# A change to a kernel

A Trainium2 kernel in Tile. Each change is traced through the code before it is run; then its result is given, and at the end why.

## The inputs

From the reference program:

~~~python
D_MODEL = 1024
BATCH = 1
SEQ = 512
DEPTH = 2
GRID_W = 64
CTX_LEN = 256
N_MIXERS = 4
GROUP_WIDTH = D_MODEL // N_MIXERS
HEAD_DIM = 64
A_HEADS = GROUP_WIDTH // HEAD_DIM
A_KV_HEADS = A_HEADS // 2
WINDOW = 128
BLK = 128
B_HEADS = GROUP_WIDTH // HEAD_DIM
B_QK_DIM = HEAD_DIM // 2
C_HEADS = GROUP_WIDTH // HEAD_DIM
RET_CHUNK = 128
D_HEADS = GROUP_WIDTH // HEAD_DIM
NA_ROWS = 8
NA_COLS = 16
NA_QCB = 16
NA_KCB = 2 * NA_QCB
D_FF = 4 * D_MODEL
ROPE_BASE = 10000.0
EPS = 1e-6
NEG_INF = -1e30
IN_WIDTHS = (A_HEADS * HEAD_DIM, A_KV_HEADS * HEAD_DIM, A_KV_HEADS * HEAD_DIM,
             2 * B_HEADS * B_QK_DIM, 2 * B_HEADS * B_QK_DIM, B_HEADS * HEAD_DIM,
             C_HEADS * HEAD_DIM, C_HEADS * HEAD_DIM, C_HEADS * HEAD_DIM, C_HEADS * HEAD_DIM,
             D_HEADS * HEAD_DIM, D_HEADS * HEAD_DIM, D_HEADS * HEAD_DIM)
IN_WIDTH = sum(IN_WIDTHS)
kernel_name = 'hybrid_parallel_heads_dit_block'
~~~

The reference program's inputs, by name, type and shape:

~~~text
x: float32 [1, 512, 1024]
c: float32 [1, 1024]
ctx: float32 [1, 256, 1024]
c_ctx: float32 [1024]
w_mod: float32 [2, 1024, 6144]
b_mod: float32 [2, 6144]
norm1_g: float32 [2, 1024]
norm2_g: float32 [2, 1024]
w_in: float32 [2, 1024, 3072]
w_out: float32 [2, 1024, 1024]
a_qnorm_g: float32 [2, 64]
a_knorm_g: float32 [2, 64]
a_sink: float32 [2, 4]
b_qnorm_g: float32 [2, 32]
b_knorm_g: float32 [2, 32]
b_lambda_q1: float32 [2, 32]
b_lambda_k1: float32 [2, 32]
b_lambda_q2: float32 [2, 32]
b_lambda_k2: float32 [2, 32]
b_subln_g: float32 [2, 64]
c_decay_fwd: float32 [2, 4]
c_decay_bwd: float32 [2, 4]
c_gn_g: float32 [2, 64]
d_qnorm_g: float32 [2, 64]
d_knorm_g: float32 [2, 64]
d_rpb: float32 [2, 4, 15, 31]
w_mlp1: float32 [2, 1024, 4096]
w_mlp2: float32 [2, 4096, 1024]
~~~

## The kernel

This version passes the check below.

~~~python
import math
from contextlib import ExitStack
import numpy as np
import concourse.bass as bass
import concourse.tile as tile
from concourse import mybir
from concourse._compat import with_exitstack
F32 = mybir.dt.float32
F32R = mybir.dt.float32r
AF = mybir.ActivationFunctionType
OP = mybir.AluOpType
PSUM = bass.MemoryType.PSUM
D = 1024
NX = 512
NC_ = 256
NT = NX + NC_
DEPTH = 2
DFF = 4096
EPS = 1e-6
NEG = -1e30
KC = 8
SRC_COLS = {'a_q': 0, 'a_k': 256, 'a_v': 384, 'b_q': 512, 'b_k': 768, 'b_v': 1024,
            'c_q': 1280, 'c_k': 1536, 'c_v': 1792, 'c_g': 2048, 'd_q': 2304, 'd_k': 2560, 'd_v': 2816}
def in_tiles():
    t = []
    def add(name, base, cols):
        t.append((name, [SRC_COLS[base] + c for c in cols]))
    r64 = list(range(64))
    for r in range(2):
        add(f'aq{r}', 'a_q', [r * 64 + c for c in r64] + [(2 + r) * 64 + c for c in r64])
    add('ak', 'a_k', range(128))
    add('av', 'a_v', range(128))
    for g, parts in (('b', 'qkv'), ('c', 'qkvg'), ('d', 'qkv')):
        for u in range(2):
            for p in parts:
                add(f'{g}{p}{u}', f'{g}_{p}', range(u * 128, u * 128 + 128))
    return t
TILES = in_tiles()
TIDX = {n: i for i, (n, _) in enumerate(TILES)}
COLS = ['n1'] * 8 + ['n2'] * 8 + ['bm'] * 48 + ['aq', 'aqp', 'ak', 'akp', 'bq', 'bqp', 'bk', 'bkp', 'bs', 'cg', 'dq', 'dk']
CB = {'n1': 0, 'n2': 8, 'bm': 16}
for _i, _n in enumerate(COLS[64:]):
    CB[_n] = 64 + _i
NCOL = len(COLS)
LEAD = 0.25
MMB = 3
PTB = 2
PSB = 2
ZQ = 4
U3 = 21
WB = 4
BOOST = 100
def weave(units, ins, ats, cost_in, cost_at, tail, lead, boost):
    n = len(units)
    ready = {}
    def fill_stream():
        for i, (x, u) in enumerate(units):
            g = ins[x](u)
            done = 0
            try:
                while True:
                    done += next(g)
                    yield i + min(done / cost_in[x], 0.99)
            except StopIteration as e:
                ready[i] = e.value
            yield i + 1.0
        if tail is not None:
            done = 0
            for c in tail:
                done += c
                yield n + done / 30e3
        while True:
            yield 1e9
    fs = fill_stream()
    pos = 0.0
    for i, (x, u) in enumerate(units):
        while i not in ready:
            pos = next(fs)
        done = 0
        g = ats[x](u, *ready[i])
        while True:
            with boost():
                c = next(g, None)
            if c is None:
                break
            done += c
            goal = i + 1 + min(done / cost_at[x], 1.0) + lead
            while pos < goal:
                pos = next(fs)
    if tail is not None:
        for _ in tail:
            pass
@with_exitstack
def body(ctx: ExitStack, tc, A):
    nc = tc.nc
    V, S, G, T, SY = nc.vector, nc.scalar, nc.gpsimd, nc.tensor, nc.sync
    cons = ctx.enter_context(tc.tile_pool(name="cons", bufs=1))
    main = ctx.enter_context(tc.tile_pool(name="main", bufs=1))
    wp = ctx.enter_context(tc.tile_pool(name="wp", bufs=2))
    pp = ctx.enter_context(tc.tile_pool(name="pp", bufs=1, space=PSUM))
    dr = ctx.enter_context(tc.tile_pool(name="dr", bufs=1, space=bass.MemoryType.DRAM))
    cnt = [0]
    def nm(p):
        cnt[0] += 1
        return f"{p}{cnt[0]}"
    def psmm():
        return pp.tile([128, 512], F32, name=nm("mm"), tag="mm", bufs=MMB)
    def pst():
        return pp.tile([128, 512], F32, name=nm("pt"), tag="pt", bufs=PTB)
    def pso():
        return pp.tile([128, 512], F32, name=nm("po"), tag="po", bufs=1)
    def pss():
        return pp.tile([128, 512], F32, name=nm("ps"), tag="ps", bufs=PSB)
    S.preload_act_table_set("natural_log_exp_and_others")
    ident = cons.tile([128, 128], F32, name="ident")
    SY.dma_start(out=ident, in_=A['ident'])
    gcols = {}
    for G, w in ((1, D), (2, 64), (4, 32)):
        t = cons.tile([128, G], F32, name=f"gcol{G}")
        V.memset(t, 0.0)
        for i in range(G):
            V.memset(t[128 // G * i:128 // G * (i + 1), i:i + 1], 1.0 / w)
        gcols[G] = t
    zcol = cons.tile([128, 1], F32, name="zcol")
    V.memset(zcol, 0.0)
    epsc = cons.tile([128, 1], F32, name="epsc")
    V.memset(epsc, EPS)
    colc = cons.tile([128, 2, NCOL], F32, name="colc")
    SY.dma_start(out=colc, in_=A['cols'])
    cc = cons.tile([128, 2, 8], F32, name="cc")
    SY.dma_start(out=cc, in_=A['cc'])
    rowb = cons.tile([128, 2, 12 + 128], F32, name="rowb")
    SY.dma_start(out=rowb, in_=A['rowb'])
    ce = cons.tile([128, 2, 8], F32, name="ce")
    S.activation(ce, cc, AF.Exp, scale=-1.0)
    V.tensor_scalar(ce, ce, 1.0, None, op0=OP.add)
    V.reciprocal(ce, ce)
    sil = cons.tile([128, 8, 2], F32, name="sil")
    V.tensor_tensor(sil.rearrange("p k v -> p v k"), ce, cc, op=OP.mult)
    sel2 = cons.tile([128, 2, 2], F32, name="sel2")
    V.memset(sel2, 0.0)
    for v in range(2):
        V.memset(sel2[:, v, v:v + 1], 1.0)
    def rstd(ps, sq, n, G):
        J = n // 128
        st = ps[0][0][:, 0:J * G]
        for j in range(J):
            T.matmul(st[:, G * j:G * j + G], lhsT=sq[:, 128 * j:128 * j + 128], rhs=gcols[G], start=True, stop=True)
        e3 = cons.tile([128, 32], F32, name=nm("e3"), tag="rs", bufs=4)[:, 0:J * G]
        e4 = cons.tile([128, 32], F32, name=nm("e4"), tag="rs", bufs=4)[:, 0:J * G]
        S.activation(e3, st, AF.Ln, bias=epsc)
        S.activation(e3, e3, AF.Exp, scale=-0.5)
        V.scalar_tensor_tensor(e4, st, EPS, e3, op0=OP.add, op1=OP.mult)
        V.tensor_tensor(e4, e4, e3, op=OP.mult)
        V.scalar_tensor_tensor(e4, e4, -3.0, e3, op0=OP.add, op1=OP.mult)
        S.activation(sq[:, 0:n].rearrange("p (c r) -> p c r", r=128 // G), e4.unsqueeze(2).to_broadcast([128, J * G, 128 // G]), AF.Copy)
        for ap, s, l in ps:
            for j in range(l // 128):
                T.transpose(ap[:, 128 * j:128 * j + 128], sq[:, s + 128 * j:s + 128 * j + 128], ident)
    def split(src, hi, lo):
        S.activation(hi, src, AF.Copy)
        V.tensor_tensor(lo, src, hi.bitcast(F32), op=OP.subtract)
    def wload(src):
        res = []
        for c in range(0, 1024, 512):
            r = wp.tile([128, 512], F32, name=nm("wr"), tag="wr", bufs=3)
            SY.dma_start(out=r, in_=src[:, c:c + 512])
            hi = wp.tile([128, 512], F32R, name=nm("wh"), tag="wh", bufs=WB)
            lo = wp.tile([128, 512], F32R, name=nm("wl"), tag="wl", bufs=WB)
            split(r, hi, lo)
            res.append((hi.rearrange("p (k m) -> p k m", m=128), lo.rearrange("p (k m) -> p k m", m=128)))
        return res
    xd = None
    def halves(n):
        r = [(0, 512)]
        if n > 512:
            r.append((512, n - 512))
        return r
    def drain(g):
        try:
            while True:
                next(g)
        except StopIteration as e:
            return e.value
    def gemm(w, act, n):
        outs = [(psmm()[:, :l], s, l) for s, l in halves(n)]
        for p, s, l in outs:
            for hf, (whi, wlo) in enumerate(w):
                for k in range(4):
                    ah, al = act[4 * hf + k]
                    T.matmul(p, lhsT=whi[:, k], rhs=ah[:, s:s + l], start=(hf + k == 0), stop=False)
                    T.matmul(p, lhsT=whi[:, k], rhs=al[:, s:s + l], start=False, stop=False)
                    T.matmul(p, lhsT=wlo[:, k], rhs=ah[:, s:s + l], start=False, stop=(4 * hf + k == 7))
                    if k % 2 == 1:
                        yield 6 * l * 0.43
        return outs
    def u3(p):
        return main.tile([128, 768], F32, name=nm(p), tag="u3", bufs=U3)
    def u3r(p):
        return main.tile([128, 768], F32R, name=nm(p), tag="u3", bufs=U3)
    def zq(pool):
        return pool.tile([128, 768], F32, name=nm("zq"), tag="zq", bufs=ZQ)
    def zm(pool):
        return pool.tile([128, 768], F32, name=nm("zm"), tag="zm", bufs=2)
    def mod_cols(L, modc, row, c0, n):
        p2 = pst()
        for j in range(n):
            T.transpose(p2[:, 2 * j:2 * j + 2], row[:, 128 * j:128 * j + 128], ident[0:2, 0:2])
        V.tensor_tensor(modc[:, c0:c0 + n, :], p2[:, 0:2 * n].rearrange("p (j v) -> p j v", v=2),
                        colc[:, L, 16 + c0:16 + c0 + n].unsqueeze(2).to_broadcast([128, n, 2]), op=OP.add)
    def mods_first(modc):
        for nb in range(8):
            p = psmm()
            for a, l in ((0, 768), (768, 768), (1536, 512)):
                r = main.tile([128, 768], F32, name=nm("w0"), tag="h", bufs=16)
                SY.dma_start(out=r[:, :l], in_=A['wmod0'][nb, :, a:a + l])
                for j in range(l // 256):
                    k = a // 256 + j
                    T.matmul(p[0:2, 0:256], lhsT=sil[:, k, :], rhs=r[:, 256 * j:256 * j + 256], start=(k == 0), stop=(k == 7))
            row = wp.tile([2, 512], F32, name=nm("mrow"), tag="wr", bufs=3)
            S.activation(row[:, 0:256], p[0:2, 0:256], AF.Copy)
            mod_cols(0, modc, row, 2 * nb, 2)
    def mods_pe(L, modc, blocks):
        for nb in blocks:
            p = psmm()
            for k in range(8):
                r = wp.tile([128, 512], F32, name=nm("wr"), tag="wr", bufs=3)
                SY.dma_start(out=r, in_=A['wmod'][L, nb, k // 2][:, 512 * (k % 2):512 * (k % 2) + 512])
                T.matmul(p[0:2, :], lhsT=sil[:, k, :], rhs=r, start=(k == 0), stop=(k == 7))
                yield 858
            row = wp.tile([2, 512], F32, name=nm("mrow"), tag="wr", bufs=3)
            S.activation(row, p[0:2, :], AF.Copy)
            mod_cols(L, modc, row, 4 * nb, 4)
            yield 500
    def mods_dve(L, modc, blocks, pool):
        for nb in blocks:
            acc = pool.tile([128, 2, 512], F32, name=nm("acc"), tag="acc", bufs=2)
            for kk in range(4):
                r = pool.tile([128, 1024], F32, name=nm("wm"), tag="wm", bufs=2)
                SY.dma_start(out=r, in_=A['wmod'][L, nb, kk])
                r2 = r.rearrange("p (k m) -> p k m", m=512)
                for j in range(2):
                    k = 2 * kk + j
                    for v in range(2):
                        if k == 0:
                            V.tensor_scalar(acc[:, v], r2[:, j], sil[:, k, v:v + 1], None, op0=OP.mult)
                        else:
                            V.scalar_tensor_tensor(acc[:, v], r2[:, j], sil[:, k, v:v + 1], acc[:, v], op0=OP.mult, op1=OP.add)
                if kk < 3:
                    yield 0
            p = pst()
            for v in range(2):
                T.matmul(p[0:2, :], lhsT=sel2[:, v, :], rhs=acc[:, v], start=(v == 0), stop=(v == 1))
            row = wp.tile([2, 512], F32, name=nm("mrow"), tag="wr", bufs=3)
            S.activation(row, p[0:2, :], AF.Copy)
            mod_cols(L, modc, row, 4 * nb, 4)
            yield 0
    def sqacc(pool, acc, xk, n, first):
        if first:
            S.activation(acc[:, :n], xk, AF.Square)
        else:
            sq = zq(pool)
            S.activation(sq[:, :n], xk, AF.Square)
            V.tensor_tensor(acc[:, :n], acc[:, :n], sq[:, :n], op=OP.add)
    def nacc():
        return main.tile([128, 768], F32, name=nm("nacc"), tag="nacc", bufs=1)
    def norm(pool, acc, xt, n, gcol, modc, base):
        ps = [(pss()[:, :l], s, l) for s, l in halves(n)]
        rstd(ps, acc, n, 1)
        y = zm(pool)
        for p, s, l in ps:
            S.activation(y[:, s:s + l], p, AF.Copy)
        gs = cons.tile([128, 8, 2], F32, name=nm("gs"), tag="gs", bufs=2)
        V.tensor_scalar(gs, modc[:, base + 8:base + 16, :], 1.0, -0.5, op0=OP.add, op1=OP.mult)
        V.tensor_tensor(gs, gs, gcol.unsqueeze(2).to_broadcast([128, 8, 2]), op=OP.mult)
        h = []
        for k in range(KC):
            u = zq(pool)
            V.tensor_tensor(u[:, :n], xt(k)[:, :n], y[:, :n], op=OP.mult)
            for v, (s, l) in enumerate(halves(n)):
                V.tensor_scalar(u[:, s:s + l], u[:, s:s + l], gs[:, k, v:v + 1], modc[:, base + k, v:v + 1],
                                op0=OP.mult, op1=OP.add)
            hh = main.tile([128, 768], F32R, name=nm("hh"), tag="h", bufs=16)
            hl = main.tile([128, 768], F32R, name=nm("hl"), tag="h", bufs=16)
            split(u[:, :n], hh[:, :n], hl[:, :n])
            h.append((hh, hl))
        return h
    prev_x = None
    modcs = [cons.tile([128, 48, 2], F32, name=f"modc{L}") for L in range(DEPTH)]
    for L in range(DEPTH):
        last = L == DEPTH - 1
        nq = NX if last else NT
        lam_init = 0.8 - 0.6 * math.exp(-0.3 * L)
        cl = colc[:, L, :]
        rb = rowb[:, L, :]
        modc = modcs[L]
        att = ExitStack()
        ap_ = att.enter_context(tc.tile_pool(name=f"att{L}", bufs=1))
        if prev_x is None:
            xts = []
            for c in range(8):
                t = u3("x")
                SY.dma_start(out=t, in_=A['xT'][:, c, :])
                xts.append(t)
            xsrc = A['xT']
            mods_first(modc)
        else:
            xts = prev_x
            xsrc = xd
        if prev_x is None:
            acc1 = nacc()
            for k in range(KC):
                sqacc(ap_, acc1, xts[k], NT, k == 0)
        h = norm(ap_, acc1, lambda k: xts[k], NT, cl[:, 0:8], modc, 0)
        def col(n):
            return cl[:, CB[n]:CB[n] + 1]
        gsc = cons.tile([128, 12], F32, name=nm("gsc"), tag="gsc", bufs=2)
        GI = {}
        for i, (n, f) in enumerate((('aq', -0.5 / 8), ('aqp', -0.5 / 8), ('ak', -0.5), ('akp', -0.5),
                                    ('bq', -0.5 * 32 ** -0.5), ('bqp', -0.5 * 32 ** -0.5), ('bk', -0.5), ('bkp', -0.5),
                                    ('bs', -0.5 * (1.0 - lam_init)), ('cg', -0.5), ('dq', -0.5 / 8), ('dk', -0.5))):
            V.tensor_scalar(gsc[:, i:i + 1], col(n), f, None, op0=OP.mult)
            GI[n] = gsc[:, i:i + 1]
        lt = cons.tile([128, 64], F32, name=nm("lt"), tag="lt", bufs=2)
        ls = cons.tile([128, 3], F32, name=nm("ls"), tag="ls", bufs=2)
        V.tensor_tensor(lt[:, 0:32], rb[:, 12:44], rb[:, 44:76], op=OP.mult)
        V.tensor_tensor(lt[:, 32:64], rb[:, 76:108], rb[:, 108:140], op=OP.mult)
        V.tensor_reduce(ls[:, 0:2], lt.rearrange("p (a b) -> p a b", b=32), axis=mybir.AxisListType.X, op=OP.add)
        S.activation(ls[:, 0:2], ls[:, 0:2], AF.Exp)
        V.tensor_scalar(ls[:, 2:3], ls[:, 0:1], ls[:, 1:2], lam_init, op0=OP.subtract, op1=OP.add)
        nlam = cons.tile([128, 1], F32, name=nm("nlam"), tag="nlam", bufs=2)
        V.tensor_scalar(nlam, ls[:, 2:3], -1.0, None, op0=OP.mult)
        lg = cons.tile([128, 8], F32, name=nm("lg"), tag="lg", bufs=2)
        lsg_emit(nc, cons, nm, rb[:, 4:12], lg)
        nlg = cons.tile([128, 8], F32, name=nm("nlg"), tag="nlg", bufs=2)
        V.tensor_scalar(nlg, lg, -1.0, None, op0=OP.mult)
        of = [None] * 8
        def oft(c):
            of[c] = u3("of")
            return of[c]
        def inproj(name, n):
            return (yield from gemm(wload(A['win'][L, TIDX[name]]), h, n))
        def perm(ap):
            return ap[:, 0:512].rearrange("p (b r c) -> p r b c", b=4, r=8, c=16)
        def nat(ap):
            return ap.rearrange("p (r b c) -> p r b c", b=4, r=8, c=16)
        def hltile(nn):
            return u3r(nn)
        def ropetab(kind, gc, gp):
            t = ap_.tile([128, 2, 512], F32, name=nm("rt"), tag="grp", bufs=3)
            SY.dma_start(out=t, in_=A['rope' + kind])
            V.tensor_scalar(t[:, 0], t[:, 0], gc, None, op0=OP.mult)
            V.tensor_scalar(t[:, 1], t[:, 1], gp, None, op0=OP.mult)
            return t
        def qk(name, n, G, tab=None, gc=None, mask=None, permute=False):
            ps = yield from inproj(name, n)
            sq, t = zq(ap_), zq(ap_)
            for p, s, l in ps:
                if permute and s == 0:
                    S.activation(perm(sq), nat(p), AF.Square)
                else:
                    S.activation(sq[:, s:s + l], p, AF.Square)
            for p, s, l in ps:
                if tab is not None and s == 0:
                    sh = zq(ap_)
                    V.stream_shuffle(sh[:, 0:512], p, mask)
                    V.tensor_tensor(t[:, 0:512], p, tab[:, 0], op=OP.mult)
                    V.tensor_tensor(sh[:, 0:512], sh[:, 0:512], tab[:, 1], op=OP.mult)
                    V.tensor_tensor(t[:, 0:512], t[:, 0:512], sh[:, 0:512], op=OP.add)
                elif permute and s == 0:
                    S.activation(perm(t), nat(p), AF.Copy, scale=gc)
                else:
                    S.activation(t[:, s:s + l], p, AF.Copy, scale=gc)
            yield 0
            rstd(ps, sq, n, G)
            yield n * 1.7
            for p, s, l in ps:
                V.tensor_tensor(t[:, s:s + l], t[:, s:s + l], p, op=OP.mult)
            hi, lo = hltile("qh"), hltile("ql")
            split(t[:, :n], hi[:, :n], lo[:, :n])
            yield 0
            return hi, lo
        def vt(name, permute=False):
            ps = yield from inproj(name, NT)
            raw = zq(ap_)
            for p, s, l in ps:
                if permute and s == 0:
                    S.activation(perm(raw), nat(p), AF.Copy)
                else:
                    S.activation(raw[:, s:s + l], p, AF.Copy)
            vv = ap_.tile([128, 2, 6, 128], F32R, name=nm("vv"), tag="v", bufs=2)
            for s, l in halves(NT):
                p = pst()
                j0, nj = s // 128, l // 128
                for j in range(nj):
                    T.transpose(p[:, 128 * j:128 * j + 128], raw[:, s + 128 * j:s + 128 * j + 128], ident)
                pv = p[:, :l].rearrange("p (j h c) -> p h j c", h=2, c=64)
                split(pv, vv[:, :, j0:j0 + nj, 0:64], vv[:, :, j0:j0 + nj, 64:128])
                yield l
            return vv
        def mm3(out, lh, ll, rh, rl, start, stop):
            T.matmul(out, lhsT=lh, rhs=rh, start=start, stop=False)
            T.matmul(out, lhsT=lh, rhs=rl, start=False, stop=False)
            T.matmul(out, lhsT=ll, rhs=rh, start=False, stop=stop)
        def pvmm(po, c0, l, vv, hh, t, ph, pl, start, stop):
            if stop:
                T.matmul(po[0:64, c0:c0 + l], lhsT=vv[:, hh, t, 0:64], rhs=pl, start=False, stop=False)
            T.matmul(po[:, c0:c0 + l], lhsT=vv[:, hh, t], rhs=ph, start=start, stop=stop)
            if not stop:
                T.matmul(po[0:64, c0:c0 + l], lhsT=vv[:, hh, t, 0:64], rhs=pl, start=False, stop=False)
        def evac_t(po, l):
            ev = ap_.tile([64, 512], F32, name=nm("ev"), tag="PT", bufs=4)
            S.activation(ev[:, :l], po[64:128, :l], AF.Copy)
            return ev
        def ptile():
            return ap_.tile([128, 768], F32, name=nm("P"), tag="P", bufs=4)
        def smalls():
            return cons.tile([128, 16], F32, name=nm("sm"), tag="sm", bufs=8)
        def ptt():
            return (ap_.tile([128, 512], F32R, name=nm("pth"), tag="PT", bufs=4),
                    ap_.tile([128, 512], F32R, name=nm("ptl"), tag="PT", bufs=4))
        def rowmax(dst, src, init, acc):
            V.tensor_tensor_reduce(dst, src, zcol.to_broadcast([128, src.shape[-1]]), 1.0, init, OP.add, OP.max, acc)
        def band_pair(items, sinks):
            sm = smalls()
            psc = pss()
            res = []
            for i, (n, q, k, mask) in enumerate(items):
                qs = slice(128 * n, 128 * n + 128)
                mm3(psc[:, 256 * i:256 * i + 256], q[0][:, qs], q[1][:, qs], k[0][:, 512:768], k[1][:, 512:768], True, True)
            yield 700
            for i, (n, q, k, mask) in enumerate(items):
                win = [] if n >= 4 else [t for t in (n - 1, n, n + 1) if 0 <= t < 4]
                w = 128 * len(win)
                P = ptile()
                rowmax(P[:, w:w + 256], psc[:, 256 * i:256 * i + 256], NEG if sinks is None else sinks[:, i:i + 1], sm[:, i:i + 1])
                if w:
                    qs = slice(128 * n, 128 * n + 128)
                    ks = slice(128 * win[0], 128 * win[0] + w)
                    ps = pss()
                    mm3(ps[:, :w], q[0][:, qs], q[1][:, qs], k[0][:, ks], k[1][:, ks], True, True)
                    V.tensor_tensor_reduce(P[:, :w], ps[:, :w], mask, 1.0, sm[:, i:i + 1], OP.add, OP.max, sm[:, 2 + i:3 + i])
                    yield 450
                res.append((P, win + [4, 5], w))
            ms = sm[:, 2:4] if res[0][2] else sm[:, 0:2]
            V.tensor_scalar(sm[:, 4:6], ms, -1.0, None, op0=OP.mult)
            for i, (P, _, w) in enumerate(res):
                S.activation(P[:, :w + 256], P[:, :w + 256], AF.Exp, bias=sm[:, 4 + i:5 + i], accum_out=sm[:, 6 + i:7 + i])
            if sinks is not None:
                V.tensor_tensor(sm[:, 10:12], sm[:, 4:6], sinks, op=OP.add)
                S.activation(sm[:, 10:12], sm[:, 10:12], AF.Exp)
                V.tensor_tensor(sm[:, 6:8], sm[:, 6:8], sm[:, 10:12], op=OP.add)
            V.reciprocal(sm[:, 12:14], sm[:, 6:8])
            for i, (P, _, w) in enumerate(res):
                S.activation(P[:, :w + 256], P[:, :w + 256], AF.Copy, scale=sm[:, 12 + i:13 + i])
            yield 0
            return [(P, kts) for P, kts, _ in res]
        nblk = 4 if last else 6
        m16 = [(i + 16) % 32 for i in range(32)]
        m8 = [i ^ 8 for i in range(32)]
        tabs = {}
        def grptile():
            return ap_.tile([128, 1024], F32, name=nm("gp"), tag="grp", bufs=3)
        def in_a(_):
            tabq, tabk = ropetab('A', GI['aq'], GI['aqp']), ropetab('A', GI['ak'], GI['akp'])
            k = yield from qk('ak', NT, 2, tabk, GI['ak'], m16)
            v = yield from vt('av')
            q = []
            for r in range(2):
                q.append((yield from qk(f'aq{r}', nq, 2, tabq, GI['aq'], m16)))
            return q, k, v
        def at_a(_, q, k, v):
            vv = v
            amask = grptile()
            SY.dma_start(out=amask[:, 0:384], in_=A['amask'])
            o = [oft(0), oft(1)]
            for n in range(nblk):
                po = pso()
                for g in range(2):
                    rows = slice(64 * g, 64 * g + 64)
                    kr = (k[0][rows], k[1][rows])
                    am = amask[:, {0: 128}.get(n, 0):{3: 256}.get(n, 384)]
                    Ps = yield from band_pair([(n, (q[r][0][rows], q[r][1][rows]), kr, am) for r in range(2)],
                                              rb[:, 2 * g:2 * g + 2])
                    kts = Ps[0][1]
                    for i in range(0, len(kts), 2):
                        kk = kts[i:i + 2]
                        pt = pst()
                        for a in range(len(kk)):
                            for r in range(2):
                                T.transpose(pt[:, 256 * a + 128 * r:256 * a + 128 * r + 128],
                                            Ps[r][0][:, 128 * (i + a):128 * (i + a) + 128], ident)
                        pth, ptl = ptt()
                        l = 256 * len(kk)
                        split(pt[:, :l], pth[:, :l], ptl[:, :l])
                        for a, t in enumerate(kk):
                            cs = slice(256 * a, 256 * a + 256)
                            pvmm(po, 256 * g, 256, vv, g, t, pth[:, cs], ptl[:, cs], i + a == 0, i + a == len(kts) - 1)
                        yield 540 * len(kk)
                ev = evac_t(po, 512)
                for g in range(2):
                    for r in range(2):
                        c = 256 * g + 128 * r
                        V.tensor_tensor(o[r][64 * g:64 * g + 64, 128 * n:128 * n + 128], po[0:64, c:c + 128],
                                        ev[:, c:c + 128], op=OP.add)
        def headnorm(raw, n):
            sq = zm(ap_)
            S.activation(sq[:, :n], raw[:, :n], AF.Square)
            ps = [(pss()[:, :l], s, l) for s, l in halves(n)]
            rstd(ps, sq, n, 2)
            return ps
        def in_b(u):
            if u == 0:
                tabs['b'] = ropetab('B', GI['bq'], GI['bqp']), ropetab('B', GI['bk'], GI['bkp'])
            tabq, tabk = tabs['b']
            k = yield from qk(f'bk{u}', NT, 4, tabk, GI['bk'], m8)
            v = yield from vt(f'bv{u}')
            q = yield from qk(f'bq{u}', nq, 4, tabq, GI['bq'], m8)
            return q, k, v
        def at_b(u, q, k, v):
            vv = v
            raw = oft(2 + u)
            for hh in range(2):
                st = []
                for j in range(2):
                    m = 32 * (2 * hh + j)
                    qs = u3r("qs")
                    ks = u3r("ks")
                    for i in range(4):
                        SY.dma_start(out=qs[32 * i:32 * i + 32, :nq].bitcast(F32), in_=q[i // 2][m:m + 32, :nq].bitcast(F32))
                        SY.dma_start(out=ks[32 * i:32 * i + 32, :].bitcast(F32), in_=k[i % 2][m:m + 32, :].bitcast(F32))
                    st.append((qs, ks))
                rows = slice(64 * hh, 64 * hh + 64)
                for n2 in range(nblk // 2):
                    Ps = []
                    lo_k = 0 if n2 < 2 else 512
                    nk = 768 - lo_k
                    for n in (2 * n2, 2 * n2 + 1):
                        sm = smalls()
                        qsl = slice(128 * n, 128 * n + 128)
                        psc = pss()
                        for j in range(2):
                            T.matmul(psc[:, 256 * j:256 * j + 256], lhsT=st[j][0][:, qsl], rhs=st[j][1][:, 512:768], start=True, stop=True)
                        Pj = []
                        for j in range(2):
                            P = ptile()
                            rowmax(P[:, 512 - lo_k:768 - lo_k], psc[:, 256 * j:256 * j + 256], NEG, sm[:, j:j + 1])
                            if lo_k == 0:
                                ps = pss()
                                T.matmul(ps, lhsT=st[j][0][:, qsl], rhs=st[j][1][:, 0:512], start=True, stop=True)
                                rowmax(P[:, 0:512], ps, sm[:, j:j + 1], sm[:, 2 + j:3 + j])
                            Pj.append(P)
                        V.tensor_scalar(sm[:, 6:8], sm[:, 2:4] if lo_k == 0 else sm[:, 0:2], -1.0, None, op0=OP.mult)
                        yield 330
                        for j in range(2):
                            S.activation(Pj[j][:, :nk], Pj[j][:, :nk], AF.Exp, bias=sm[:, 6 + j:7 + j], accum_out=sm[:, 4 + j:5 + j])
                        V.reciprocal(sm[:, 8:10], sm[:, 4:6])
                        V.tensor_scalar(sm[:, 10:11], sm[:, 9:10], nlam, None, op0=OP.mult)
                        S.activation(Pj[0][:, :nk], Pj[0][:, :nk], AF.Copy, scale=sm[:, 8:9])
                        V.scalar_tensor_tensor(Pj[0][:, :nk], Pj[1][:, :nk], sm[:, 10:11], Pj[0][:, :nk], op0=OP.mult, op1=OP.add)
                        Ps.append(Pj[0])
                        yield 330
                    po = pso()
                    kts = list(range(lo_k // 128, 6))
                    for i in range(0, len(kts), 2):
                        pt = pst()
                        for a in range(2):
                            for b in range(2):
                                T.transpose(pt[:, 256 * a + 128 * b:256 * a + 128 * b + 128],
                                            Ps[b][:, 128 * (i + a):128 * (i + a) + 128], ident)
                        pth, ptl = ptt()
                        split(pt, pth, ptl)
                        for a in range(2):
                            cs = slice(256 * a, 256 * a + 256)
                            t = kts[i + a]
                            pvmm(po, 0, 256, vv, hh, t, pth[:, cs], ptl[:, cs], i + a == 0, i + a == len(kts) - 1)
                        yield 1080
                    ev = evac_t(po, 256)
                    V.tensor_tensor(raw[rows, 256 * n2:256 * n2 + 256], po[0:64, 0:256], ev[:, 0:256], op=OP.add)
            for p, s, l in headnorm(raw, nq):
                V.scalar_tensor_tensor(raw[:, s:s + l], raw[:, s:s + l], GI['bs'], p, op0=OP.mult, op1=OP.mult)
        def cqk(name, n, sc):
            ps = yield from inproj(name, n)
            t = zq(ap_)
            for p, s, l in ps:
                S.activation(t[:, s:s + l], p, AF.Copy, scale=sc)
            hi, lo = hltile("cqh"), hltile("cql")
            split(t[:, :n], hi[:, :n], lo[:, :n])
            return hi, lo
        def in_c(u):
            k = yield from cqk(f'ck{u}', NT, 1.0)
            v = yield from vt(f'cv{u}')
            q = yield from cqk(f'cq{u}', nq, 0.125)
            ps = yield from inproj(f'cg{u}', nq)
            gt, ge = u3("gt"), zq(ap_)
            for p, s, l in ps:
                S.activation(ge[:, s:s + l], p, AF.Exp, scale=-1.0)
                S.activation(gt[:, s:s + l], p, AF.Copy)
            V.tensor_scalar(ge[:, :nq], ge[:, :nq], 1.0, None, op0=OP.add)
            V.reciprocal(ge[:, :nq], ge[:, :nq])
            V.scalar_tensor_tensor(gt[:, :nq], gt[:, :nq], GI['cg'], ge[:, :nq], op0=OP.mult, op1=OP.mult)
            yield 0
            return q, k, v, gt
        def at_c(u, q, k, v, gt):
            vv = v
            raw = oft(4 + u)
            for hh in range(2):
                hd = 2 * u + hh
                rows = slice(64 * hh, 64 * hh + 64)
                lf, nlb = lg[:, hd:hd + 1], nlg[:, 4 + hd:5 + hd]
                tb = grptile()
                tx = ap_.tile([128, 2, 512], F32, name=nm("tx"), tag="grp", bufs=3)
                SY.dma_start(out=tb[:, 0:896], in_=A['dd'][:, 0:896])
                SY.dma_start(out=tx.rearrange("p t i -> p (t i)"), in_=A['dd'][:, 896:1920])
                tn = zm(ap_)
                V.tensor_scalar(tn[:, 0:128], tb[:, 384:512], 0.0, lf, op0=OP.max, op1=OP.mult)
                V.tensor_scalar(tb[:, 384:512], tb[:, 384:512], 0.0, nlb, op0=OP.min, op1=OP.mult)
                V.tensor_tensor(tb[:, 384:512], tb[:, 384:512], tn[:, 0:128], op=OP.add)
                S.activation(tb[:, 384:512], tb[:, 384:512], AF.Exp)
                V.tensor_tensor(tb[:, 384:512], tb[:, 384:512], ident, op=OP.add)
                S.activation(tb[:, 0:384], tb[:, 0:384], AF.Exp, scale=nlb)
                S.activation(tb[:, 512:896], tb[:, 512:896], AF.Exp, scale=lf)
                for t in range(2):
                    tw = zm(ap_)
                    SY.dma_start(out=tw[:, 0:512], in_=A['dd'][:, 1920 + 512 * t:2432 + 512 * t])
                    S.activation(tw[:, 0:512], tw[:, 0:512], AF.Exp, scale=nlb)
                    S.activation(tx[:, t], tx[:, t], AF.Exp, scale=lf)
                    V.tensor_tensor(tx[:, t], tx[:, t], tw[:, 0:512], op=OP.add)
                qh, ql, kh, kl = (t[rows] for t in (*q, *k))
                for part in range(1 if last else 2):
                    l = 512 if part == 0 else 256
                    qs = slice(512 * part, 512 * part + l)
                    kts = [4, 5, 0, 1, 2, 3] if part == 0 else [4, 5]
                    po = pso()
                    for i, t in enumerate(kts):
                        p = pss()
                        ks = slice(128 * t, 128 * t + 128)
                        mm3(p[:, :l], kh[:, ks], kl[:, ks], qh[:, qs], ql[:, qs], True, True)
                        yield 3 * l * .43
                        if part == 0:
                            dk = tx[:, t - 4] if t >= 4 else tb[:, 384 - 128 * t:384 - 128 * t + 512]
                        else:
                            dk = tb[:, 384 - 128 * (t - 4):384 - 128 * (t - 4) + 256]
                        P = ptile()
                        V.tensor_tensor(P[:, :l], p[:, :l], dk, op=OP.mult)
                        pth, ptl = ptt()
                        split(P[:, :l], pth[:, :l], ptl[:, :l])
                        pvmm(po, 0, l, vv, hh, t, pth[:, :l], ptl[:, :l], i == 0, i == len(kts) - 1)
                        yield 3 * l * .43
                    ev = evac_t(po, l)
                    V.tensor_tensor(raw[rows, qs], po[0:64, :l], ev[:, :l], op=OP.add)
            V.tensor_tensor(gt[:, :nq], gt[:, :nq], raw[:, :nq], op=OP.mult)
            for p, s, l in headnorm(raw, nq):
                V.tensor_tensor(raw[:, s:s + l], gt[:, s:s + l], p, op=OP.mult)
        def in_d(u):
            k = yield from qk(f'dk{u}', NT, 2, None, GI['dk'], None, True)
            v = yield from vt(f'dv{u}', True)
            q = yield from qk(f'dq{u}', nq, 2, None, GI['dq'], None, True)
            return q, k, v
        def at_d(u, q, k, v):
            vv = v
            od = oft(6 + u)
            for hh in range(2):
                hd = 2 * u + hh
                rows = slice(64 * hh, 64 * hh + 64)
                bt = grptile()
                SY.dma_start(out=bt[:, 0:896], in_=A['dbias'][L, hd])
                dm = {0: bt[:, 0:256], 1: bt[:, 256:640], 2: bt[:, 256:640], 3: bt[:, 640:896], 4: None, 5: None}
                qr, kr = (q[0][rows], q[1][rows]), (k[0][rows], k[1][rows])
                for n2 in range(nblk // 2):
                    Pb = yield from band_pair([(n, qr, kr, dm[n]) for n in (2 * n2, 2 * n2 + 1)], None)
                    slots = []
                    for t in ([4, 5, 0, 1, 2, 3]):
                        has = [b for b in range(2) if t in Pb[b][1]]
                        if has:
                            slots.append((t, has))
                    po = pso()
                    groups, cur, used = [], [], 0
                    for t, has in slots:
                        if used + len(has) > 4:
                            groups.append(cur)
                            cur, used = [], 0
                        cur.append((t, has, used))
                        used += len(has)
                    groups.append(cur)
                    ns = len(slots)
                    si = 0
                    for gr in groups:
                        pt = pst()
                        l = 0
                        for t, has, off in gr:
                            for i, b in enumerate(has):
                                j = Pb[b][1].index(t)
                                T.transpose(pt[:, 128 * (off + i):128 * (off + i) + 128],
                                            Pb[b][0][:, 128 * j:128 * j + 128], ident)
                                l = 128 * (off + i) + 128
                        pth, ptl = ptt()
                        split(pt[:, :l], pth[:, :l], ptl[:, :l])
                        for t, has, off in gr:
                            cs = slice(128 * off, 128 * (off + len(has)))
                            pvmm(po, 128 * has[0], 128 * len(has), vv, hh, t, pth[:, cs], ptl[:, cs], si == 0, si == ns - 1)
                            si += 1
                        yield 1080
                    ev = evac_t(po, 256)
                    if n2 < 2:
                        dst = od[rows, 0:512].rearrange("p (r b c) -> p b r c", b=4, r=8, c=16)[:, 2 * n2:2 * n2 + 2]
                        src = [x[0:64, 0:256].rearrange("p (b r c) -> p b r c", b=2, r=8, c=16) for x in (po, ev)]
                        V.tensor_tensor(dst, src[0], src[1], op=OP.add)
                    else:
                        V.tensor_tensor(od[rows, 512:768], po[0:64, 0:256], ev[:, 0:256], op=OP.add)
        units = [('a', 0), ('b', 0), ('b', 1), ('c', 0), ('c', 1), ('d', 0), ('d', 1)]
        ins = {'a': in_a, 'b': in_b, 'c': in_c, 'd': in_d}
        ats = {'a': at_a, 'b': at_b, 'c': at_c, 'd': at_d}
        per = (7800 if not last else 5200)
        cost_in = {'a': 4.2 * per, 'b': 3.2 * per, 'c': 4.1 * per, 'd': 3.2 * per}
        cost_at = {x: (c if not last else c * .82) for x, c in {'a': 38e3, 'b': 21e3, 'c': 19e3, 'd': 21e3}.items()}
        weave(units, ins, ats, cost_in, cost_at, mods_pe(0, modc, range(4, 12)) if L == 0 else None, LEAD, lambda: tc.high_priority(offset=BOOST))
        att.close()
        mlp = ExitStack()
        mp = mlp.enter_context(tc.tile_pool(name=f"mlp{L}", bufs=1))
        osp = []
        for c in range(8):
            hi = main.tile([128, 768], F32R, name=nm("oh"), tag="h", bufs=16)
            lo = main.tile([128, 768], F32R, name=nm("ol"), tag="h", bufs=16)
            split(of[c][:, :nq], hi[:, :nq], lo[:, :nq])
            osp.append((hi, lo))
        xts = [None] * 8
        acc2 = nacc()
        for m in range(8):
            xr = u3("xr")
            SY.dma_start(out=xr[:, :nq], in_=xsrc[:, m, :nq])
            ps = drain(gemm(wload(A['wout'][L, m]), osp, nq))
            xts[m] = u3("x")
            for v, (p, s, l) in enumerate(ps):
                V.scalar_tensor_tensor(xts[m][:, s:s + l], p, modc[:, 16 + m, v:v + 1], xr[:, s:s + l],
                                       op0=OP.mult, op1=OP.add)
            sqacc(mp, acc2, xts[m][:, :nq], nq, m == 0)
        h2 = norm(mp, acc2, lambda k: xts[k], nq, cl[:, 8:16], modc, 24)
        if not last:
            xd = dr.tile([128, 8, 768], F32, name="xd")
        md = mods_dve(L + 1, modcs[L + 1], range(12), mp) if not last else iter(())
        for Q in range(4):
            mid = []
            for f in range(8):
                ps = drain(gemm(wload(A['w1'][L, 8 * Q + f]), h2, nq))
                next(md, None)
                r = zq(mp)
                for p, s, l in ps:
                    S.activation(r[:, s:s + l], p, AF.Relu)
                S.activation(r[:, :nq], r[:, :nq], AF.Square)
                hi = u3r("mh")
                lo = mp.tile([128, 768], F32R, name=nm("ml"), tag="mid", bufs=10)
                V.tensor_copy(hi[:, :nq], r[:, :nq])
                V.tensor_tensor(lo[:, :nq], r[:, :nq], hi[:, :nq].bitcast(F32), op=OP.subtract)
                mid.append((hi, lo))
            for m in range(8):
                ps = drain(gemm(wload(A['w2'][L, Q, m]), mid, nq))
                next(md, None)
                for v, (p, s, l) in enumerate(ps):
                    xx = xts[m][:, s:s + l]
                    V.scalar_tensor_tensor(xx, p, modc[:, 40 + m, v:v + 1], xx, op0=OP.mult, op1=OP.add)
                if Q == 3:
                    if not last:
                        if m == 0:
                            acc1 = nacc()
                        sqacc(mp, acc1, xts[m][:, :], NT, m == 0)
                    if last:
                        SY.dma_start(out=A['out'][:, m, :], in_=xts[m][:, 0:512])
                    else:
                        SY.dma_start(out=xd[:, m, :], in_=xts[m][:, :])
        prev_x = xts
        for _ in md:
            pass
        mlp.close()
def lsg_emit(nc, pool, nm, src, dst):
    V, S = nc.vector, nc.scalar
    n = src.shape[-1]
    def t(p):
        return pool.tile([128, n], F32, name=nm(p), tag="lsg", bufs=8)
    e, s, q, r = t("le"), t("ls"), t("lq"), t("lr")
    V.tensor_scalar(s, src, -1.0, None, op0=OP.mult)
    V.tensor_tensor(s, s, src, op=OP.min)
    S.activation(e, s, AF.Exp)
    V.tensor_scalar(s, e, 2.0, None, op0=OP.add)
    V.reciprocal(s, s)
    V.tensor_tensor(s, s, e, op=OP.mult)
    V.tensor_tensor(q, s, s, op=OP.mult)
    terms = 9
    V.memset(r, 2.0 / (2 * terms + 1))
    for i in range(terms - 1, -1, -1):
        V.tensor_tensor(r, r, q, op=OP.mult)
        V.tensor_scalar(r, r, 2.0 / (2 * i + 1), None, op0=OP.add)
    V.tensor_tensor(r, r, s, op=OP.mult)
    V.tensor_scalar(s, src, 0.0, None, op0=OP.min)
    V.tensor_tensor(dst, s, r, op=OP.subtract)
def _consts():
    f = np.float32
    c = {'ident': np.eye(128, dtype=f)}
    pos = np.arange(NX)
    rc = np.stack([(pos // 64), (pos % 64)]).astype(f)
    def rope(dh, reps):
        half = dh // 4
        fr = (f(10000.0) ** (-np.arange(half, dtype=f) / f(half))).astype(f)
        cos, sin = np.zeros((dh, NX), f), np.zeros((dh, NX), f)
        for a in range(2):
            ang = (rc[a][None, :] * fr[:, None]).astype(f)
            co, si = np.cos(ang.astype(np.float64)).astype(f), np.sin(ang.astype(np.float64)).astype(f)
            b = a * 2 * half
            cos[b:b + half] = co
            cos[b + half:b + 2 * half] = co
            sin[b:b + half] = -si
            sin[b + half:b + 2 * half] = si
        return np.ascontiguousarray(np.stack([np.tile(cos, (reps, 1)), np.tile(sin, (reps, 1))], 1))
    c['ropeA'] = rope(64, 2)
    c['ropeB'] = rope(32, 4)
    q = np.arange(128)[:, None]
    k = np.arange(128)[None, :]
    prev = np.where(k >= q, 0.0, NEG)
    nxt = np.where(k <= q, 0.0, NEG)
    z = np.zeros((128, 128))
    c['amask'] = np.concatenate([prev, z, nxt], 1).astype(f)
    i = np.arange(512)
    u = np.concatenate([np.arange(-384, 512), i + 256, i + 128, i - 512, i - 640])[None, :]
    c['dd'] = (u - np.arange(128)[:, None]).astype(f)
    return c
def _dbias_index():
    bad = 15 * 31
    qr, qc = np.arange(128) // 16, np.arange(128) % 16
    def blk(n, t):
        kr, kc = np.arange(128) // 16, np.arange(128) % 16 + 16 * t
        qcol = qc + 16 * n
        cs = np.clip(qcol - 8, 0, 48)
        dr = kr[None, :] - qr[:, None] + 7
        dc = np.clip(kc[None, :] - qcol[:, None] + 15, 0, 30)
        ok = (kc[None, :] >= cs[:, None]) & (kc[None, :] < cs[:, None] + 16)
        return np.where(ok, dr * 31 + dc, bad)
    return np.concatenate([blk(0, 0), blk(0, 1), blk(1, 0), blk(1, 1), blk(1, 2), blk(3, 2), blk(3, 3)], 1)
def _pack(inp):
    f = np.float32
    g = {k: np.asarray(v) for k, v in inp.items()}
    a = dict(_consts())
    xT = np.concatenate([g['x'][0], g['ctx'][0]], 0).T
    a['xT'] = np.ascontiguousarray(xT.reshape(8, 128, NT).transpose(1, 0, 2))
    a['cc'] = np.ascontiguousarray(np.stack([g['c'][0].reshape(8, 128).T, g['c_ctx'].reshape(8, 128).T], 1))
    perm = np.array([c for _, cols in TILES for c in cols])
    wi = g['w_in'][:, :, perm].reshape(DEPTH, 8, 128, 24, 128).transpose(0, 3, 2, 1, 4)
    a['win'] = np.ascontiguousarray(wi).reshape(DEPTH, 24, 128, 1024)
    rp = np.arange(1024)
    ar = []
    for r in range(2):
        for gg in range(2):
            ar += list(range((2 * gg + r) * 64, (2 * gg + r) * 64 + 64))
    rp[:256] = ar
    wo = g['w_out'][:, rp, :].reshape(DEPTH, 8, 128, 8, 128).transpose(0, 3, 2, 1, 4)
    a['wout'] = np.ascontiguousarray(wo).reshape(DEPTH, 8, 128, 1024)
    w1 = g['w_mlp1'].reshape(DEPTH, 8, 128, 32, 128).transpose(0, 3, 2, 1, 4)
    a['w1'] = np.ascontiguousarray(w1).reshape(DEPTH, 32, 128, 1024)
    w2 = g['w_mlp2'].reshape(DEPTH, 4, 8, 128, 8, 128).transpose(0, 1, 4, 3, 2, 5)
    a['w2'] = np.ascontiguousarray(w2).reshape(DEPTH, 4, 8, 128, 1024)
    wm = g['w_mod'].reshape(DEPTH, 4, 2, 128, 12, 512).transpose(0, 4, 1, 3, 2, 5)
    a['wmod'] = np.ascontiguousarray(wm).reshape(DEPTH, 12, 4, 128, 1024)
    w0 = g['w_mod'][0, :, :2048].reshape(8, 128, 8, 256).transpose(2, 1, 0, 3)
    a['wmod0'] = np.ascontiguousarray(w0).reshape(8, 128, 2048)
    cols = np.zeros((128, DEPTH, NCOL), f)
    def part(n):
        half = n // 4
        i = np.arange(n)
        return (i // (2 * half)) * 2 * half + (i % (2 * half) + half) % (2 * half)
    for l in range(DEPTH):
        cols[:, l, 0:8] = g['norm1_g'][l].reshape(8, 128).T
        cols[:, l, 8:16] = g['norm2_g'][l].reshape(8, 128).T
        cols[:, l, 16:64] = g['b_mod'][l].reshape(48, 128).T
        for n, src, d in (('aq', 'a_qnorm_g', 64), ('ak', 'a_knorm_g', 64), ('bq', 'b_qnorm_g', 32), ('bk', 'b_knorm_g', 32)):
            v = g[src][l]
            cols[:, l, CB[n]] = np.tile(v, 128 // d)
            cols[:, l, CB[n + 'p']] = np.tile(v[part(d)], 128 // d)
        for n, src in (('bs', 'b_subln_g'), ('cg', 'c_gn_g'), ('dq', 'd_qnorm_g'), ('dk', 'd_knorm_g')):
            cols[:, l, CB[n]] = np.tile(g[src][l], 2)
    a['cols'] = cols
    row = np.concatenate([g['a_sink'], g['c_decay_fwd'], g['c_decay_bwd'], g['b_lambda_q1'], g['b_lambda_k1'],
                          g['b_lambda_q2'], g['b_lambda_k2']], 1)
    a['rowb'] = np.ascontiguousarray(np.broadcast_to(row[None], (128,) + row.shape))
    idx = _dbias_index()
    rpb = g['d_rpb'].reshape(DEPTH, 4, 15 * 31)
    rpb = np.concatenate([rpb, np.full((DEPTH, 4, 1), NEG, f)], 2)
    a['dbias'] = np.ascontiguousarray(rpb[:, :, idx])
    return a
def kernel(**inputs):
    import concourse.bacc as _bacc
    from concourse.bass_utils import run_bass_kernel_spmd as _run
    nc = _bacc.Bacc("TRN2", target_bir_lowering=False, num_devices=1)
    arrays, A = {}, {}
    for n, a in _pack(inputs).items():
        a = np.ascontiguousarray(a)
        arrays[f"in_{n}_dram"] = a
        A[n] = nc.dram_tensor(f"in_{n}_dram", a.shape, mybir.dt.from_np(a.dtype), kind="ExternalInput").ap()
    A['out'] = nc.dram_tensor("out_0_dram", (128, 8, NX), F32, kind="ExternalOutput").ap()
    with tile.TileContext(nc) as tc:
        body(tc, A)
    r = _run(nc, [arrays], core_ids=[0])
    o = np.asarray(r.results[0]["out_0_dram"])
    return np.ascontiguousarray(o.transpose(2, 1, 0).reshape(1, NX, D))
~~~

## The check

Each version is built for the chip and then run in the instruction-level simulator with its race detector on. The run must end, and the outputs must be finite and agree with the reference within bounds. A version can fail by a data race, a semaphore race, a deadlock, NaN or inf, wrong values, a read of memory that it has not written, or a refusal by the build. The simulator fills memory that was never written with NaN and refuses most reads of bytes that still belong to an earlier tile. Tile gives a tile its slot at its first write; tiles of one tag take their slots in the order in which the code first writes them, while other ready work may be reordered; a deadlock over slots is found when the kernel is built.

## Change 1, to the kernel above

~~~diff
--- before.py
+++ after.py
@@ -47,7 +47,8 @@
 PTB = 2
 PSB = 2
 ZQ = 4
-U3 = 21
+U3 = 26
+MID = 5
 WB = 4
 BOOST = 100
 def weave(units, ins, ats, cost_in, cost_at, tail, lead, boost):
@@ -263,7 +264,7 @@
             S.activation(sq[:, :n], xk, AF.Square)
             V.tensor_tensor(acc[:, :n], acc[:, :n], sq[:, :n], op=OP.add)
     def nacc():
-        return main.tile([128, 768], F32, name=nm("nacc"), tag="nacc", bufs=1)
+        return u3("nacc")
     def norm(pool, acc, xt, n, gcol, modc, base):
         ps = [(pss()[:, :l], s, l) for s, l in halves(n)]
         rstd(ps, acc, n, 1)
@@ -413,7 +414,7 @@
             S.activation(ev[:, :l], po[64:128, :l], AF.Copy)
             return ev
         def ptile():
-            return ap_.tile([128, 768], F32, name=nm("P"), tag="P", bufs=4)
+            return u3("P")
         def smalls():
             return cons.tile([128, 16], F32, name=nm("sm"), tag="sm", bufs=8)
         def ptt():
@@ -749,7 +750,7 @@
                     S.activation(r[:, s:s + l], p, AF.Relu)
                 S.activation(r[:, :nq], r[:, :nq], AF.Square)
                 hi = u3r("mh")
-                lo = mp.tile([128, 768], F32R, name=nm("ml"), tag="mid", bufs=10)
+                lo = mp.tile([128, 768], F32R, name=nm("ml"), tag="mid", bufs=MID)
                 V.tensor_copy(hi[:, :nq], r[:, :nq])
                 V.tensor_tensor(lo[:, :nq], r[:, :nq], hi[:, :nq].bitcast(F32), op=OP.subtract)
                 mid.append((hi, lo))
~~~

### Trace

1. The diff by hunk.
 - `U3 = 26` replaces 21, and `MID = 5` is new. Tag "u3" in pool `main` gains five slots of 3072 bytes.
 - `nacc()` returns `u3("nacc")`; the single-slot tag "nacc" disappears from `main`.
 - `ptile()` returns `u3("P")`; tag "P" with four slots disappears from `ap_`.
 - The `lo` tiles of the MLP ("ml", tag "mid" in `mp`) go from 10 slots to 5.

2. Space. In the attention phase the old sum was 21 + 1 + 4 = 26 tiles of 3072 bytes, and the new one is 26 tiles. That is 79872 bytes both ways. In the MLP phase `main` was 22 such tiles and is now 26, which adds 12288 bytes, while "mid" drops by 5 * 3072 = 15360 bytes. Neither phase grows, so the build has no new reason to refuse for space.

3. `nacc` as a u3 tile. `sqacc` with `first` true writes `acc[:, :n]` by `S.activation(..., AF.Square)`, and `rstd` later reads columns 0 to n of the same tile. For `acc2` in the last layer n is 512, and the read is `sq[:, 0:n]` with n = 512. Every byte read has a writer. The dtype is F32 as before, and `T.matmul` takes it against F32 `gcols`, so the operand types are unchanged.

4. `P` as a u3 tile. Does it keep more live than 26 slots hold? In `at_a`, k has two tiles and the two q pairs have four, so six; `oft` adds two. The prefetch of unit b at `lead` 0.25 adds at most its k and q, four more. With four P tiles that is 16. In `at_b` with u=1, `of` holds four, q and k four, and `qs`/`ks` four per `hh`, eight if two `hh` overlap. The prefetch of c brings up to five with `gt`, and P brings four: 25. Later units add to `of` but drop the `qs`/`ks` tiles: at `at_d` u=1, eight `of`, four q/k and the P tiles. At the c/d boundary, `of` six, q, k, `gt` five, prefetch five, P up to four give 20. No tile there has a release that depends on a later first write beyond these counts. The order question closes on the sums, at least by hand.

5. MLP, u3 side. Eight `xts`, eight "mh" and `acc1` when `m == 0` at Q == 3 make 17. The next Q's "mh" tiles take the nine spare slots and then slots freed by the previous `mid`. This holds.

6. MLP, the "mid" tag. How many `lo` tiles are live at once? The loop `for f in range(8)` writes one per trip with `V.tensor_tensor(lo[:, :nq], r[:, :nq], hi..., op=OP.subtract)` and does `mid.append((hi, lo))`. The readers come only after the loop: `gemm(wload(A['w2'][L, Q, m]), mid, nq)` for m from 0 to 7. Inside `gemm`, `ah, al = act[4 * hf + k]` runs over hf 0, 1 and k 0 to 3, and `rhs=al[:, s:s + l]` reads every one of the eight `lo` tiles.

7. By hand for L=0, Q=0. Trips f=0 to 4 write lo0 to lo4, filling slots 0 to 4. At f=5, lo5's first write needs a slot, so one of lo0 to lo4 must be released. Each is released only after its last reader, which is in the m=7 gemm. The m=0 gemm comes earlier on TensorE, and its hf=1, k=1 step reads lo5 as `rhs=al`. Could reordering help? The accumulation of m=0 has one group into `p`, closed by `stop=(4 * hf + k == 7)`, which needs lo7; and even with any order among gemms, lo0's release needs all eight m passes. Those passes hold PSUM tiles of tag "mm", with `MMB = 3`; m=7 cannot get its `psmm()` slots until earlier passes have been evacuated, and evacuation needs their complete sums, lo5 included.

8. So lo5 waits for a release of lo0 to lo4, that release waits for the m=7 gemm, and that gemm waits through the PSUM slots for gemms that read lo5. With 10 slots the eight live tiles fitted; with 5 the cycle closes. It does not depend on timing, and the tag's first writes are taken in code order, so no schedule avoids it.

9. Weighing. The u3 merges of `nacc` and `P` come out neutral in space in the attention phase and ample in slots by the counts above; if one were too tight, it would also be a slot deadlock. The certain fault is the ring of 5 for eight simultaneously live `ml` tiles, met in the first MLP block when the scheduler allocates slots. Nothing runs, so no race, NaN or wrong value can come before it. The forecast is a deadlock found at build.

Verdict before the run: it deadlocks (chance of passing: 2 in 100).

### Result

The version deadlocked.

~~~text
DeadlockException: Deadlock detected!
Tile ml1485_6841 (needed by I-6843, InstTensorTensor from kernel.py::755) is waiting for a slot of tag 'mid' of pool 'mlp0' (bufs=5); all of that tag's slots are held by ml1421_6449, ml1433_6525, ml1445_6601, ml1460_6688, ml1473_6765.
Tile wh1536_7156 (needed by I-7158, InstActivation from kernel.py::162) is waiting for a slot of tag 'wh' of pool 'wp' (bufs=4); all of that tag's slots are held by wh1517_7015, wh1524_7080, wh1527_7086, wh1533_7150.
Tile mrow1551_7289 (needed by I-7290, InstActivation from kernel.py::256) is waiting for a slot of tag 'wr' of pool 'wp' (bufs=3); all of that tag's slots are held by wr1535_7154, wr1541_7218, wr1544_7224.
Tile mm1530_7091 (needed by I-7116, InstMatmult from kernel.py::192) is waiting for a slot of tag 'mm' of pool 'pp' (bufs=3); all of that tag's slots are held by mm1519_7019, mm1520_7020, mm1529_7090.
Tile acc1653_7969 (needed by I-7972, InstTensorScalarPtr from kernel.py::247) is waiting for a slot of tag 'acc' of pool 'mlp0' (bufs=2); all of that tag's slots are held by acc1561_7361, acc1601_7653.
Tile wm1678_8122 (needed by I-8123, InstDMACopy from kernel.py::241) is waiting for a slot of tag 'wm' of pool 'mlp0' (bufs=2); all of that tag's slots are held by wm1654_7970, wm1666_8046.
If the tiles on a line above must be live at the same time, raise bufs= for their tag or give some of them another tag.
  line 899, in kernel: with tile.TileContext(nc) as tc:
~~~

## Trying a fix

Steps 6 to 8 of the trace found it. The message's ml1485 is lo5, waiting on tag 'mid' with bufs=5, and the five holders ml1421 to ml1473 are lo0 to lo4. The three lo tiles beyond MID can take spare u3 slots; eight mid slots would cost 9216 more bytes.

~~~diff
--- before.py
+++ after.py
@@ -751,5 +751,5 @@
                 S.activation(r[:, :nq], r[:, :nq], AF.Square)
                 hi = u3r("mh")
-                lo = mp.tile([128, 768], F32R, name=nm("ml"), tag="mid", bufs=MID)
+                lo = mp.tile([128, 768], F32R, name=nm("ml"), tag="mid", bufs=MID) if f < MID else u3r("ml")
                 V.tensor_copy(hi[:, :nq], r[:, :nq])
                 V.tensor_tensor(lo[:, :nq], r[:, :nq], hi[:, :nq].bitcast(F32), op=OP.subtract)
~~~

Each block now takes exactly five mid slots, plus three u3 slots. MLP demand on u3 peaks at eight xts, eight mh, three ml and acc1: 20 of 26. No pool grows and the dtype stays F32R. Recounting attention in code order gives no more than 23 live u3 tiles, the most in the second b unit. The remaining risk is the later slot order, above all layer 1, which the stopped build did not reach; the margin makes that unlikely. Chance of passing: 92 in 100.

The patched version passed the check.

The run confirms that eight simultaneously live `lo` tiles now have slots and that layer 1 builds; the patched version was not run on a chip. The patch cures the fault and keeps `MID = 5`. It gives up three spare "u3" slots per block, so less room for the next block's tiles. Another place to mend: put all eight `lo` in "u3", which makes 25 of 26 with `acc1`; this was not run.

## Why change 1 failed

The slots of a tag must cover the tiles that must be live at the same time. The rule rests on two facts: Tile gives a slot at the first write, and it frees one only after the last use. The `lo` tiles are collected in `mid` and read by every `w2` gemm, so eight must live together. The earlier `bufs=10` covered them with two to spare.

On a chip. The build stops while the instructions are being ordered, so no program exists and nothing reaches a chip.

The trace in hindsight. The forecast was right, and steps 6 to 8 decided it.

Step 4 is false in "prefetch of c brings up to five". At the end of `at_b` with u=1, `weave` fills to 4.25 in layer 0. The k gemm of the second c unit ends near 4.248, so its two k tiles are made too: seven. The step's own sum would then be 27, but the first `hh` has finished with its four `qs`/`ks` tiles by then, so at most 23 need to be live.

Step 4 is also false in "prefetch five" at the c/d boundary: of what `in_d` returns only q and k are u3 tiles, four, so its own terms sum to 19, not 20.

Step 5 is false in "the nine spare slots": `acc1` exists only at Q == 3, so before a next Q 16 tiles are live and ten slots are spare.

Step 9's claim on the u3 merges of `nacc` and `P` was open after the first run, which stopped in the first MLP. The patched version keeps both merges and `U3 = 26` and passes, so those slots suffice, even with three `ml` tiles added.

To carry over. When a change cuts the slots of a tag whose tiles are collected in a list and read after the loop, count the list's tiles of that tag that are live together against the new bufs.
